# A change to a kernel

A Trainium2 kernel in raw Bass. Each change is traced through the code before it is run; then its result is given, and at the end why.

## The inputs

From the reference program:

~~~python
D_MODEL = 1024
BATCH = 1
SEQ = 512
DEPTH = 1
M_HEADS = 4
M_V_DIM = 128
M_QK_DIM = 64
M_CHUNK = 64
A_HEADS = 8
A_HEAD_DIM = 64
WINDOWS = (128, 512, 2048)
DILATIONS = (1, 4, 16)
ROT_DIM = A_HEAD_DIM // 4
ROPE_THETA = 500000.0
MIX_WIDTH = M_HEADS * M_V_DIM + A_HEADS * A_HEAD_DIM
IN_SPLITS = (M_HEADS * M_QK_DIM, M_HEADS * M_QK_DIM, M_HEADS * M_V_DIM, M_HEADS * M_V_DIM,
             4 * M_HEADS, A_HEADS * A_HEAD_DIM, A_HEADS * A_HEAD_DIM, A_HEADS * A_HEAD_DIM)
IN_COLS = sum(IN_SPLITS)
D_FF = 2816
N_MOD = 9
HALF_STEP = 0.5
EPS = 1e-6
NEG_INF = -1e30
DEPTH_2 = 2
RMS_EPS = 1e-6
LN_EPS = 1e-5
MIX_WIDTH_2 = D_MODEL
POOL_WIDTH = MIX_WIDTH_2 // 2
POOL_WINDOWS = (2, 4, 8, 16)
POOL_GROUPS = len(POOL_WINDOWS)
POOL_GROUP_DIM = POOL_WIDTH // POOL_GROUPS
SSM_WIDTH = MIX_WIDTH_2 - POOL_WIDTH
SSM_GROUP_DIM = 16
SSM_GROUPS = SSM_WIDTH // SSM_GROUP_DIM
SSM_STATE = 64
DT_MIN = 0.001
DT_MAX = 0.1
CONV_CHANNELS = D_MODEL
CONV_KERNEL = 31
def setup_inputs(seed=0):
    out = dict(first_inputs(seed))
    for name, value in second_inputs(seed + 1).items():
        if name != "x":
            out[name + "_2"] = value
    return out
def setup_inputs(seed=0):
    import zlib
    import numpy as np
    out = dict(_drawn_inputs(seed))
    spreads = {}
    factors = {'g_ffn1': 8.0,
     'g_mix': 7.428,
     'g_q': 8.0,
     'g_k': 8.0,
     'g_mh': 64.0,
     'g_ffn2': 8.0,
     'pool_scale_2': 3.244,
     'ssm_log_dt_2': 19.77,
     'ssm_a_re_2': 64.0,
     'ssm_a_im_2': 19.319,
     'ssm_b_re_2': 30.32,
     'ssm_b_im_2': 29.632,
     'ssm_c_re_2': 30.032,
     'ssm_c_im_2': 30.176,
     'conv_b_2': 4.371,
     'conv_ln_g_2': 2.742,
     'conv_ln_b_2': 8.0}
    for name, (base, spread) in spreads.items():
        noise = np.random.default_rng([zlib.crc32(name.encode()), seed]).standard_normal(out[name].shape)
        drawn = base * np.exp(spread * noise) if base else spread * noise
        out[name] = __import__('jax').numpy.asarray(drawn.astype(out[name].dtype))
    for name, factor in factors.items():
        out[name] = (out[name] * factor).astype(out[name].dtype)
    return out
~~~

## The kernel

This version passes the check below. Parts that the changes do not touch are left out, as marked.

~~~python
from contextlib import ExitStack
import numpy as np
import concourse.bass as bass
from concourse import mybir
F32 = mybir.dt.float32
F32R = mybir.dt.float32r
ALU = mybir.AluOpType
ACT = mybir.ActivationFunctionType
P = 128
S = 512
D = 1024
KT = D // P
ST = S // P
FF = 2816
HALF = FF // P // 2
RING = 4
EPS = 1e-6
T_MIX = 6 * HALF
T_OUT = T_MIX + 25
T_FFN = [0, T_OUT + KT]
# ... lines 21 to 29 left out
N_FIN, N_EVEN, N_ODD, N_LAST = 3, 4, 5, 6
# ... lines 31 to 49 left out
TAPS = 31
PE_TAPS = [0] * 6 + [8, 9]
POOL_TAPS = [13] * 6 + [11, 8]
DVE_TAPS = [TAPS - 1 - p - q for p, q in zip(POOL_TAPS, PE_TAPS)]
# ... lines 54 to 71 left out
G_MH, POOL_SC, D_SKIP, G_Q, G_K, GATE_B, N_COLS = 88, 92, 96, 100, 101, 102, 103
# ... lines 73 to 77 left out
ADA_ORDER = [1, 0]
def constants():
# ... lines 80 to 85 left out
    half = DH // 8
# ... lines 87 to 95 left out
    heads = np.kron(np.eye(2, dtype=f), np.ones((DH, DH), f))
# ... lines 97 to 99 left out
        pick[4 + h, GR + h] = pick[12 + h, GR + 32 + h] = 1
    edge = np.stack([w / np.minimum(np.arange(16) + 1.0, w) for w in (2, 4, 8, 16)]).astype(f)
# ... lines 102 to 110 stand in the diff
    eng.wait_ge(sem, value)
def rounds(eng, first, last, body, peel=False):
    if peel:
        body(first)
        first += 1
    if first < last:
# ... lines 117 to 122 left out
def build_program(nc, a, out):
    ctx = ExitStack()
    with ctx:
        place = [(nc.sbuf_base + 31) // 32 * 32]
        at_of = {}
# ... lines 128 to 133 left out
        def sem(name):
            return ctx.enter_context(nc.semaphore(name))
        xT = sb("xT", [P, KT, S])
        h_hi = sb("h_hi", [P, KT, S], F32R)
        h_lo = sb("h_lo", [P, KT, S], F32R)
        a_hi = sb("a_hi", [P, HALF * S], F32R)
        a_lo = sb("a_lo", [P, HALF * S], F32R)
        w_hi = sb("w_hi", [P, RING, KT, P], F32R)
        w_lo = sb("w_lo", [P, RING, KT, P], F32R)
        w_in = sb("w_stage", [P, RING, KT, P])
        ident = sb("ident", [P, P])
        ones = sb("ones", [P, P])
        cols = sb("cols", [P, N_COLS])
        bada = sb("bada", [P, 72])
        mod = sb("mod", [P, 72])
        gs = sb("gs", [P, 3 * KT])
        gate = sb("gate", [P, 3 * KT])
        cs = sb("cs", [P, KT])
        eps = sb("eps", [P, 1])
        rs = sb("rs", [P, S])
        sq = sb("sq", [P, 2, S])
        tmp = sb("tmp", [P, 2, S])
        tmp2 = sb("tmp2", [P, 2, S])
        mx = sb("mx", [P, 4, 4 * AH])
        gg = sb("gg", [P, KT])
        rcol = sb("rcol", [P, ST])
        hn = [tmp[:, 0], tmp[:, 1], tmp2[:, 0], tmp2[:, 1]]
        arena = place[0]
        def region(start, size):
            at = [start]
            def put(name, shape, dt=F32):
                off = at_of[name] = at[0]
                at[0] += (4 * int(np.prod(shape[1:])) + 31) // 32 * 32
                assert at[0] <= start + size, (name, at[0] - start - size)
                return nc.alloc_sbuf_tensor_at(name, shape, dt, offset=off)
            return put
        H_AT = at_of["h_hi"]
        put = region(arena, nc.sbuf_usable_end - arena)
# ... lines 172 to 181 left out
        put = region(at_of["a_hi"] + KT * S * 4, 3 * S * 4)
# ... lines 183 to 185 left out
        put = region(at_of["a_lo"] + KT * S * 4, 3 * S * 4)
# ... lines 187 to 200 left out
        put = region(at_of["a_hi"], 2 * MH * S * 4)
        bm = put("bm", [P, 4, S])
        e_m = put("e_m", [P, 4, S])
        put = region(at_of["a_lo"], 2 * MH * S * 4)
        hm = put("hm", [P, MH, ST, P])
        dg = put("dg", [P, 2, 2, ST, P])
        put = region(at_of["a_hi"] + 2 * MH * S * 4, 2 * S * 4)
# ... lines 208 to 212 left out
        put = region(H_AT, 2 * KT * S * 4)
        pt_a = put("pt_a", [P, 4, 2, ST, 2 * P])
        put = region(arena, nc.sbuf_usable_end - arena)
# ... lines 216 to 234 left out
        put = region(arena, nc.sbuf_usable_end - arena)
# ... lines 236 to 242 left out
        put = region(at_of["a_hi"] + 4 * S * 4, 3 * S * 4)
        pads = put("pads", [P, 2, 16 + S])
        put = region(at_of["a_hi"] + 7 * S * 4, 4 * S * 4)
        zs = put("zs", [P, 4, S])
        put = region(at_of["a_lo"] + 4 * S * 4, 7 * S * 4)
# ... lines 248 to 254 left out
        put = region(arena, nc.sbuf_usable_end - arena)
# ... lines 256 to 263 left out
        put = region(arena, nc.sbuf_usable_end - arena)
        o_rows = put("o_rows", [P, ST, D])
        put = region(at_of["a_lo"] + 2 * S * 4, 6 * S * 4)
        dgc = put("dgc", [P, sum(PE_TAPS), P])
        put = region(at_of["a_hi"] + KT * S * 4, 3 * S * 4)
        lsq = put("lsq", [P, 2, S])
        m0n = put("m0n", [P, S])
# ... lines 271 to 276 stand in the diff
        rows = sb("rows", [P, P])
        rows2 = sb("rows2", [P, P])
        ps = [ctx.enter_context(nc.psum_tensor(f"ps{i}", [P, S], F32)) for i in range(8)]
        w_loaded = [sem(f"w_loaded{i}") for i in range(RING)]
        w_hi_ready = sem("w_hi_ready")
        w_split = sem("w_split")
        w_used = sem("w_used")
# ... lines 284 to 290 stand in the diff
        sq_added, even_added, fin_chain, z_ready, pair_read = sem("sq_added"), sem("even_added"), sem("fin_chain"), sem("z_ready"), sem("pair_read")
        gs_ready = sem("gs_ready")
        hn_ready, h_hi_ready, h_ready = sem("hn_ready"), sem("h_hi_ready"), sem("h_ready")
        shift_sum, lead_ready = sem("shift_sum"), sem("lead_ready")
        silu_ready, prod_ready, a_hi_ready, a_ready = sem("silu_ready"), sem("prod_ready"), sem("a_hi_ready"), sem("a_ready")
# ... lines 296 to 336 left out
        def sublayer(sub):
            return gs[:, sub * KT:(sub + 1) * KT], mod[:, 3 * sub * KT:(3 * sub + 1) * KT]
# ... lines 339 to 348 left out
        @block.sync
        def _(sp):
            sp.wait_ge(zeroed, 1)
            sp.dma_start(rows[C_C:C_C + KT, :], a["c"].rearrange("a (r q) -> (a r) q", q=P)).then_inc(c_in, 16)
            sp.dma_start(ident[:], a["ident"]).then_inc(c_in, 16)
            sp.dma_start(x_rows[:], a["x"][0].rearrange("(t p) d -> p t d", p=P)).then_inc(x_in, 16)
            for name, at, n in ROWS[1:]:
                src = a[name]
                src = src.rearrange("a b -> (a b)") if len(src.shape) == 2 else src
                sp.dma_start(rows[at:at + n, :], src.rearrange("(r q) -> r q", q=P)).then_inc(const_in, 16)
            for name, at in (("g_q", G_Q), ("g_k", G_K)):
                for k in range(2):
                    sp.dma_start(rows[at:at + 1, 64 * k:64 * k + 64], a[name]).then_inc(const_in, 16)
            sp.dma_start(rows[GATE_B:GATE_B + 1, 0:16],
                         a["gate_bias"].rearrange("o g h -> o (g h)")).then_inc(const_in, 16)
            sp.dma_start(rows2[0:72], a["b_ada"][0].rearrange("(r q) -> r q", q=P)).then_inc(const_in, 16)
            def load(i, c, src):
                upto(sp, w_split, i * RING + (c - RING + 1))
                sp.dma_start(w_in[:, c % RING], src).then_inc(w_loaded[c % RING], 16)
# ... lines 368 to 381 stand in the diff
                        for j in range(4):
                            load(i, t0 + 2 * HALF + j, rows_of(w_dn[n], i * 4 + (f0 + j)))
                    rounds(sp, 0, 2, down)
# ... lines 385 to 387 left out
            for n, (what, _, at) in enumerate(IN_TILES):
                if what == "gates":
                    sp.wait_ge(w_split, T_MIX - RING + 1)
                    sp.dma_start(w_in[:, T_MIX % RING, :, 0:16], cols_of(a["w_in"][0], at, 16)) \
# ... lines 392 to 398 stand in the diff
            ffn(1)
            for n in range(EVEN_IN):
                load(0, T_EVEN + n, cols_of(a["even_w_in_2"][0], EVEN_TILES[n] * P))
            for q in range(4):
                sp.wait_ge(w_split, T_GLU + q - RING + 1)
                sp.dma_start(w_in[:, (T_GLU + q) % RING].rearrange("p (k m) q -> p k (m q)", m=2),
# ... lines 405 to 412 left out
            for c in range(ST):
                sp.wait_ge(out_copied[0], c + 1 if c < ST - 1 else ST + 1)
                sp.wait_ge(out_copied[1], min(c + 1, ST - 1))
                at = slice(c * 2 * P, (c + 1) * 2 * P)
                sp.dma_start(out.rearrange("(t p) d -> p t d", p=P)[:, :, at], o_rows[:, :, at]).then_inc(out_stored, 16)
            sp.wait_ge(out_stored, 16 * ST)
        @block.gpsimd
        def _(pool):
# ... lines 421 to 433 stand in the diff
                for kt in range(KT):
                    ada_load(j, j, kt)
            pool.wait_ge(prod_ready, 2 * HALF)
            pool.wait_ge(ada_done, 9 * KT)
            pool.memset(vm[:, :, :, P:P + 1], 1.0).then_inc(zeroed, 1)
            for tile, name in ((swap, "swap"), (head_ones, "head_ones")):
                pool.dma_start(tile[:], a[name]).then_inc(mix_const, 16)
            pool.wait_ge(w_used, T_MIX)
# ... lines 442 to 479 left out
                def link(ins):
                    count[0] += 1
                    ins.then_inc(pool_self, 1)
                    pool.wait_ge(pool_self, count[0])
# ... lines 484 to 637 left out
            even_mixer()
            odd_mixer()
# ... lines 640 to 646 stand in the diff
                act.activation(w_hi[:, c % RING], w_in[:, c % RING], ACT.Copy).then_inc(w_hi_ready, 1)
            def square(n, kt):
                if n == 0:
                    upto(act, sq_used, kt - 1)
                    act.activation(sq[:, kt % 2], xT[:, kt], ACT.Square).then_inc(sq_ready, 1)
# ... lines 652 to 656 left out
                act.activation(rs[:] if kt == 0 else sq[:, kt % 2], xT[:, kt], ACT.Square).then_inc(sq_ready, 1)
            def two_squares(kt):
# ... lines 659 to 664 left out
                act.activation(rs[:] if kt == 0 else ring[:, 0], xT[:, kt], ACT.Square).then_inc(sq_ready, 1)
                act.activation(tmp[:, 0] if kt == 0 else ring[:, 1], xT[:, kt], ACT.Square,
                               scale=cols[:, G_FINAL + kt:G_FINAL + kt + 1]).then_inc(sq_ready, 1)
            def scaled_hi(kt, g):
                act.activation(h_hi[:, kt], xT[:, kt], ACT.Copy, scale=g[:, kt:kt + 1]).then_inc(h_hi_ready, 1)
            def norm_rs(n):
                if n == 0:
                    act.preload_act_table_set("natural_log_exp_and_others")
# ... lines 673 to 679 stand in the diff
                act.wait_ge(sq_used, SUMMED[N_FIN])
                act.activation(tmp2[:, 0], ps[0][:], ACT.Ln, bias=eps[:], scale=1.0 / D).then_inc(ln_ready, 1)
                act.wait_ge(ln_ready, N_FIN + 1)
                act.activation(tmp2[:, 1], tmp2[:, 0], ACT.Exp, scale=-1.0).then_inc(fin_chain, 1)
                act.wait_ge(fin_chain, 1)
                act.activation(tmp2[:, 0], tmp2[:, 0], ACT.Exp, scale=-0.5).then_inc(rs_ready, 1)
                act.wait_ge(fin_chain, 2)
                act.activation(tmp2[:, 1], tmp2[:, 1], ACT.Ln, bias=eps[:], scale=1.0 / D).then_inc(ln_ready, 1)
                act.wait_ge(ln_ready, N_EVEN + 1)
                act.activation(tmp2[:, 1], tmp2[:, 1], ACT.Exp, scale=-0.5).then_inc(rs_ready, 1)
# ... lines 690 to 710 stand in the diff
                            act.activation(tmp[:, f % 2], ps[2 * (f % 2)][:], ACT.Silu).then_inc(silu_ready, 1)
                        act.wait_ge(prod_ready, i * 2 + (F0 + f + 1))
                        act.activation(a_hi[:, bass.ds(i * (2 * S) + f * S, S)], tmp2[:, f % 2], ACT.Copy) \
# ... lines 714 to 724 left out
                    if half == 1:
# ... lines 726 to 728 left out
                        for kt in range(KT):
                            act.wait_ge(x_new, X_FFN[n] + KT + kt + 1)
                            if norm_after == N_FIN:
                                if kt == 0:
                                    act.wait_ge(gs_ready, 4)
                                scaled_hi(kt, gg)
                                two_squares(kt)
                            else:
                                square(norm_after, kt)
                                scaled_hi(kt, gs[:, KT:2 * KT])
                    hi(0, t1 + 12)
            for kt in range(KT + 1):
                if kt < KT:
                    act.wait_ge(x_t, kt + 1)
                    act.activation(xT[:, kt], ps[kt][:], ACT.Copy).then_inc(x_ready, 1)
# ... lines 744 to 754 stand in the diff
                what, t, _ = IN_TILES[n]
                bank = ps[n % 4 if n < FIRST else n % 2]
                if n:
                    hi(0, T_MIX + n + 2)
                act.wait_ge(w_used, T_MIX + n + 1)
                if what == "mq":
                    act.activation(mq[:, t], bank[:], ACT.Copy).then_inc(proj_read, 1)
                elif what == "mk":
                    act.activation(mk[:, t], bank[:], ACT.Copy, scale=0.125).then_inc(proj_read, 1)
                elif what in ("aq", "ak"):
# ... lines 765 to 767 left out
                    act.activation(tmp2[:, qk % 2], bank[:], ACT.Square).then_inc(proj_read, 1)
# ... lines 769 to 893 left out
            def even_mixer():
# ... lines 895 to 928 left out
                for q in range(4):
                    hi(0, T_GLU + q + 2)
                    act.wait_ge(w_used, T_GLU + q // 2 * 2 + 2)
                    upto(act, glu_read, q - 1)
                    act.activation(tmp[:, q % 2], ps[[6, 7, 2, 3][q]][:], ACT.Tanh, scale=0.5).then_inc(glu_t, 1)
                    act.wait_ge(gp_ready, q + 1)
                    act.activation(a_hi[:, (4 + q) * S:(5 + q) * S], tmp2[:, q % 2], ACT.Copy).then_inc(mix_hi, 1)
            def pool_hi(g):
                act.wait_ge(pp_ready, g + 1)
                act.activation(a_hi[:, g * S:(g + 1) * S], zp[g], ACT.Copy).then_inc(mix_hi, 1)
            def y_half(t):
                act.wait_ge(yc_done, 3)
                act.wait_ge(y_ready, t + 1)
                act.activation(y_hi[:, t], us[:, t], ACT.Copy).then_inc(yh_ready, 1)
            def odd_mixer():
                for n in range(2):
                    hi(0, T_ODD + n + 2)
                norm_rs(N_ODD)
# ... lines 947 to 953 stand in the diff
                act.wait_ge(odd_read, 1)
                act.activation(tmp[:, 0], tmp[:, 0], ACT.Tanh, scale=0.5).then_inc(odd_read, 1)
                for n in range(1, 3 * KT):
                    if n >= 2:
                        hi(0, T_ODD + n + 2)
                    act.wait_ge(w_used, T_ODD + n + 1)
                    t = n // 3
                    if n % 3 == 0:
                        upto(act, g_ready, t - 1)
                        act.activation(tmp[:, t % 2], ps[n % 4][:], ACT.Tanh, scale=0.5).then_inc(odd_read, 1)
                    if n % 3 == 2:
                        act.activation(zo[:, t], ps[n % 4][:], ACT.Silu).then_inc(odd_read, 1)
                        first_tap(t)
                    if n == 9:
                        act.wait_ge(mean_sum, 1)
                        act.activation(m0n[:], ps[6][:], ACT.Copy, scale=-1.0 / P).then_inc(m0_ready, 1)
# ... lines 970 to 996 left out
                for t in range(KT + 1):
                    if t >= 3 and T_OOUT + t + 1 < T_END:
                        hi(0, T_OOUT + t + 1)
                    if t < KT:
                        act.wait_ge(cn_ready, t + 1)
                        upto(act, yo_ready, t - 1)
                        act.activation(tmp[:, t % 2], cv[:, t], ACT.Silu, scale=cols[:, LN_G + t:LN_G + t + 1],
                                       bias=cols[:, LN_B + t:LN_B + t + 1]).then_inc(cs_ready, 1)
# ... lines 1005 to 1016 left out
            def first_tap(t):
                act.wait_ge(g_ready, t + 1)
                upto(act, cv_ready, t - 1)
                act.activation(pacc[:, t % 2], gb[:, t % 2, 0:S], ACT.Identity, scale=cw[:, t, 0:1],
                               bias=cols[:, CONV_B + t:CONV_B + t + 1]).then_inc(tap_ready, 1)
# ... lines 1022 to 1038 left out
            for kt in (1, 3, 5):
                act.wait_ge(out_t, kt + 1)
                for st in range(ST):
                    ins = act.activation(o_rows[:, st, kt * P:(kt + 1) * P], ps[kt][:, st * P:(st + 1) * P], ACT.Copy,
                                         scale=rcol[:, st:st + 1])
                ins.then_inc(out_copied[1], 1)
        @block.vector
        def _(dve):
            chain = [0]
            mo_done = [0] * MH
            def link(ins):
                chain[0] += 1
                ins.then_inc(dve_self, 1)
                dve.wait_ge(dve_self, chain[0])
            def lo(i, c):
                dve.wait_ge(w_hi_ready, i * RING + (c + 1))
                dve.tensor_tensor(w_lo[:, c % RING], w_in[:, c % RING], w_hi[:, c % RING].bitcast(F32),
                                  ALU.subtract).then_inc(w_split, 1)
            def ada_add(q, kt):
                acc = ada_sum_of(q)
                dve.wait_ge(ada_in[kt], q * 16 + 16)
                if kt == 0:
                    if not (isinstance(q, int) and q < 2):
                        dve.wait_ge(ada_sum, q)
                    dve.tensor_scalar(acc, ada_w[:, 0], cs[:, 0:1], None, ALU.mult).then_inc(ada_done, 1)
                else:
                    dve.wait_ge(ada_done, q * KT + kt)
                    dve.scalar_tensor_tensor(acc, ada_w[:, kt], cs[:, kt:kt + 1], acc,
                                             ALU.mult, ALU.add).then_inc(ada_done, 1)
            def ada_col(q, j):
                dve.wait_ge(ada_sum, q + 1)
                dve.tensor_tensor(mod[:, bass.ds(j * KT, KT)], ps[7][:, 0:KT], bada[:, bass.ds(j * KT, KT)],
                                  ALU.add).then_inc(mod_ready, 1)
            def scale_cols(sub, g):
                at = (3 * sub + 1) * KT
                dve.scalar_tensor_tensor(gs[:, sub * KT:(sub + 1) * KT], mod[:, at:at + KT], 1.0,
                                         cols[:, g:g + KT], ALU.add, ALU.mult).then_inc(gs_ready, 1)
            def modulate(n, m, scale, shift):
# ... lines 1077 to 1088 stand in the diff
                        dve.scalar_tensor_tensor(h_lo[:, j], hn[j % 4], shift[:, j:j + 1],
                                                 h_hi[:, j].bitcast(F32), ALU.add, ALU.subtract).then_inc(h_ready, 1)
            def add_square(n, kt):
                if 1 <= kt < KT - 1:
                    dve.wait_ge(sq_ready, squares(n, kt))
                    acc, src = rs[:], (sq if kt % 2 else tmp2)[:, 0] if n == N_FIN else sq[:, kt % 2]
# ... lines 1095 to 1099 left out
            def scaled_lo(m, kt, g):
                dve.wait_ge(h_hi_ready, m * KT + kt + 1)
                dve.scalar_tensor_tensor(h_lo[:, kt], xT[:, kt], g[:, kt:kt + 1], h_hi[:, kt].bitcast(F32),
                                         ALU.mult, ALU.subtract).then_inc(h_ready, 1)
            def ffn(n, sub, ada, aside=None):
# ... lines 1105 to 1119 stand in the diff
                            .then_inc(a_ready, 1)
                    def two(i, q):
                        hidden(i, 1, q)
                        hidden(i, 2, q)
                        if q is not None:
                            ada_col(q, q)
# ... lines 1126 to 1133 left out
                    if ada and half == 0:
                        dve.wait_ge(mod_ready, 3)
# ... lines 1136 to 1146 left out
                    for kt in range(KT):
                        if kt < KT - 1:
                            dve.wait_ge(down_done, (2 * n + half) * (KT - 1) + kt + 1)
                        else:
                            dve.wait_ge(w_used, t1 + HALF)
# ... lines 1152 to 1155 left out
                        if half and n == 0:
                            add_square(1, kt - 1)
                            if kt:
                                scaled_lo(H_LEAD[1], kt - 1, gs[:, KT:2 * KT])
                        if half and n == 1 and kt:
                            add_square(N_FIN, kt - 1)
                            scaled_lo(H_EVEN, kt - 1, gg)
# ... lines 1163 to 1187 stand in the diff
                dve.wait_ge(v_t, v + 1)
                if v == 4:
                    dve.wait_ge(qk_done, 8)
                dve.tensor_copy(dst, ps[bank][:].rearrange("p (t q) -> p t q", q=P)).then_inc(v_done, 1)
            def project_posts():
                for n in range(FIRST + 1):
                    if n < FIRST:
                        what, t, _ = IN_TILES[n]
                        if n:
# ... lines 1197 to 1207 stand in the diff
                        keep_v(n - 6, 4 + n % 2)
                    if n >= 1 and IN_TILES[n - 1][0] == "mo":
# ... lines 1210 to 1385 left out
            def project_out(t0, gates, norm_after, bank0=1):
                h_at, scale = (H_ODD, cols[:, G_ODD:G_ODD + KT]) if norm_after == N_ODD else (H_LEAD[2], gs[:, 2 * KT:3 * KT])
# ... lines 1388 to 1566 left out
            def odd_mixer():
# ... lines 1568 to 1591 left out
                def taps(t, third):
                    first = TAPS - DVE_TAPS[t]
# ... lines 1594 to 1626 left out
                for n in range(3 * KT + 3):
                    if 2 <= n < 3 * KT:
                        lo(0, T_ODD + n + 2)
# ... lines 1630 to 1636 stand in the diff
                        merge(t - 2)
                    if n == 9:
                        centre(0)
                        centre(1)
                    if n % 3 == 1 and 1 < n < 3 * KT:
                        dve.wait_ge(w_used, T_ODD + n + 1)
# ... lines 1643 to 1658 left out
                dve.scalar_tensor_tensor(lsq[:, 0], ps[7][:], 1.0 / D, lsq[:, 0], ALU.mult, ALU.subtract).then_inc(lr_ready, 1)
# ... lines 1660 to 1662 left out
                for t in range(KT + 2):
                    if t < KT:
                        if t >= 2:
                            link(deviate(t))
                        dve.tensor_tensor(cv[:, t], cv[:, t], rs[:], ALU.mult).then_inc(cn_ready, 1)
                    if 1 <= t <= KT:
                        dve.wait_ge(cs_ready, t)
                        dve.tensor_tensor(zo[:, t - 1], tmp[:, (t - 1) % 2], zo[:, t - 1], ALU.mult).then_inc(yo_ready, 1)
                    if t >= 2:
                        dve.wait_ge(mix_hi, 2 * KT + t - 1)
                        at = slice((t - 2) * S, (t - 1) * S)
                        dve.tensor_tensor(a_lo[:, at], zo[:, t - 2], a_hi[:, at].bitcast(F32), ALU.subtract) \
                            .then_inc(mix_ready, 1)
# ... lines 1676 to 1682 stand in the diff
            ffn(1, 2, False, set_up)
            even_mixer()
            project_out(T_EOUT, None, N_ODD, 4)
            odd_mixer()
            for n in range(KT):
                if n < KT - 1:
                    dve.wait_ge(out_done, n + 1)
                else:
                    dve.wait_ge(w_used, T_END)
# ... lines 1692 to 1694 left out
            for kt in (0, 2, 4, 6, 7):
                dve.wait_ge(out_t, kt + 1)
                dve.tensor_tensor(o_rows[:, :, kt * P:(kt + 1) * P], ps[kt % 7][:].rearrange("p (t q) -> p t q", q=P),
                                  rcol[:].unsqueeze(2).to_broadcast([P, ST, P]), ALU.mult).then_inc(out_copied[0], 1)
        @block.tensor
        def _(pe):
            pe.wait_ge(c_in, 32)
            pe.wait_ge(zeroed, 3)
            pe.transpose(ps[7][:, 0:KT], rows[C_C:C_C + KT, :], ident[0:KT, 0:KT]).then_inc(cols_t, 1)
# ... lines 1704 to 1710 stand in the diff
            pe.wait_ge(const_in, 16 * (len(ROWS) - 1 + 4 + 1 + 1))
            pe.wait_ge(x_ready, 3)
            pe.transpose(ps[1][:, 0:N_COLS], rows[0:N_COLS, :], ident[0:N_COLS, 0:N_COLS]).then_inc(cols_t, 1)
# ... lines 1714 to 1720 stand in the diff
                    pe.wait_ge(even_added, KT - 2)
                else:
                    pe.wait_ge(sq_added, added(n, KT - 2))
                pe.wait_ge(sq_ready, squares(n, KT - 1))
                pe.matmul(ps[bank][:], ones[:], acc, start=True, stop=False)
# ... lines 1726 to 1731 stand in the diff
                                   start=True, stop=True)
                mm.then_inc(ada_sum, 1)
            def three(bank, slot, k, rhs_hi, rhs_lo, start, stop):
                pe.matmul(bank, w_hi[:, slot, k], rhs_hi, start=start, stop=False, skip_group_check=True)
                pe.matmul(bank, w_hi[:, slot, k], rhs_lo, start=False, stop=False, skip_group_check=True)
                return pe.matmul(bank, w_lo[:, slot, k], rhs_hi, start=False, stop=stop, skip_group_check=True)
            def project(i, c, bank):
                pe.wait_ge(w_split, i * RING + (c + 1))
                for k in range(KT):
                    mm = three(ps[bank][:], c % RING, k, h_hi[:, k], h_lo[:, k], k == 0, k == KT - 1)
                mm.then_inc(w_used, 1)
            def lead(m, c, shift, n_out=P):
                pe.wait_ge(w_split, c + 1)
                for k in range(KT):
                    if k == 3:
                        norm_total(m, 1, rs[:]).then_inc(sq_used, 1)
                    pe.wait_ge(h_ready, H_LEAD[m] * KT + k + 1)
                    mm = three(ps[0][:], c % RING, k, h_hi[:, k], h_lo[:, k], k == 0, k == KT - 1)
                    mm.then_inc(pair_read if k < KT - 1 else w_used, 1)
                for k in range(KT):
# ... lines 1752 to 1757 stand in the diff
                    pe.wait_ge(h_ready, h_from + k + 1)
                    for j in range(2):
                        mm = three(ps[bank0 + j][:], (c + j) % RING, k, h_hi[:, k], h_lo[:, k], k == 0, k == KT - 1)
                        if k == KT - 1:
                            mm.then_inc(w_used, 1)
            def ffn(n, norm_before, norm_after, ada, aside=None):
                for half in range(2):
# ... lines 1765 to 1770 stand in the diff
                            return
                        upto(pe, prod_ready, i * 2 + (F0 + f - 1))
                        for j in range(2):
                            project(i, t0 + 2 * f + j, 2 * (f % 2) + j)
                    def two(i, q):
                        hidden(i, 1)
                        hidden(i, 2)
                        if q is not None:
                            ada_reduce(q)
                    if half:
                        pe.wait_ge(x_new, before + 2)
                        hidden(0, 0)
                        pe.wait_ge(x_new, before + KT)
# ... lines 1784 to 1790 stand in the diff
                        rounds(pe, with_ada, HALF // 2, lambda i: two(i, None))
                    else:
# ... lines 1793 to 1796 left out
                    pe.wait_ge(prod_ready, F0 + HALF)
                    if ada:
                        pe.wait_ge(mod_ready, [7, 9][half])
                    for j in range(8):
                        pe.wait_ge(w_split, t1 + j + 1)
# ... lines 1802 to 1805 left out
                        mm.then_inc(w_used, 1)
                    pe.wait_ge(w_split, t1 + HALF)
                    pe.wait_ge(a_ready, F0 + HALF)
                    for kt in range(KT):
                        for j in range(8, HALF):
                            mm = three(ps[kt][:], (t1 + j) % RING, kt, a_hi[:, j * S:(j + 1) * S],
                                       a_lo[:, j * S:(j + 1) * S], False, j == HALF - 1)
                            if kt == KT - 1:
                                mm.then_inc(w_used, 1)
                        if kt < KT - 1:
# ... lines 1816 to 1827 stand in the diff
                upto(pe, v_done, v - 1 if bank > 2 else v)
                for st in range(ST):
                    mm = pe.transpose(ps[bank][:, st * P:(st + 1) * P], sq[:, v % 2, st * P:(st + 1) * P], ident[:])
# ... lines 1831 to 1858 left out
            def mlstm():
# ... lines 1860 to 1870 left out
                def sums(i):
                    d = i // 4
# ... lines 1873 to 1879 stand in the diff
                        pe.wait_ge(p_ready, 2 * i + r + 1)
                        for tt in range(a0 // P, a1 // P):
# ... lines 1882 to 1886 left out
                def parts_of_tiles(first):
                    for j in range(first, first + PER_STEP // 2):
                        m, k = divmod(j, KT)
                        n = FIRST + m
                        if k == 0:
                            pe.wait_ge(w_split, T_MIX + n + 1)
# ... lines 1893 to 2141 left out
            def odd_mixer():
# ... lines 2143 to 2145 left out
                def pe_taps(t):
                    first = of_tiles(PE_TAPS, t)
# ... lines 2148 to 2273 left out
~~~

## The check

Each version is built for the chip and then run in the instruction-level simulator with its race detector on. The run must end, and the outputs must be finite and agree with the reference within bounds. A version can fail by a data race, a semaphore race, a deadlock, NaN or inf, wrong values, a read of memory that it has not written, or a refusal by the build. The simulator fills memory that was never written with NaN and refuses most reads of bytes that still belong to an earlier tile. The race detector takes semaphore waits and drains, with what follows from them, as order. Queue order serves between TensorE's matmuls and transposes, except in the row-tile case below; on another engine it does not order a compute instruction's write after an earlier compute instruction's read, whatever the distance. It also counts as data races, when nothing orders them, two engines on one PSUM bank and 32-partition quadrant, reads included; two matmuls from different row tiles of one tiling mode into one bank and quadrant; and two Pool instructions in which different Q7 cores both read or both write the same 16 partitions, the cores being counted from each operand's start partition. A wait on an engine's compute instruction covers its earlier compute instructions. Most reads of SBUF or PSUM bytes last written under another tensor's name are refused, padding included.

## Change 1, to the kernel above

~~~diff
--- before.py
+++ after.py
@@ -102,9 +102,9 @@
     return {"pool_edge": np.ascontiguousarray(np.broadcast_to(edge, (P, 4, 16))), "ident": np.eye(P, dtype=f), "ln_count": ln_count, "causal": causal,
             "rope_cos": np.tile(cos, (2, 1)), "rope_sin": np.tile(sin, (2, 1)),
             "swap": swap, "head_ones": heads, "pick": pick}
-H_LEAD, H_NORM, H_EVEN, H_ODD = [None, 1, 3], [0, 2, 4], 5, 6
+H_LEAD, H_NORM, H_EVEN, H_ODD = [0, 2, 4], [1, 3, 5], 6, 7
 def read_by_lead(m, k):
-    return ([None, 0, 1][m] * (KT - 1)) + k + 1
+    return m * (KT - 1) + k + 1
 def upto(eng, sem, value):
     if isinstance(value, int) and value <= 0:
         return
@@ -271,6 +271,8 @@
         mats_d = nc.dram_tensor("mats_d", [4, P, SEC, MAT * P], F32).ap()
         put = region(at_of["a_hi"], HALF * S * 4)
         x_rows = put("x_rows", [P, ST, D])
+        put = region(at_of["a_lo"] + KT * S * 4, S * 4)
+        cs_wide = put("cs_wide", [P, KT, 32])
         ada_w = sb("ada_w", [P, KT, D])
         ada_acc = sb("ada_acc", [P, D])
         ada_acc1 = sb("ada_acc1", [P, D])
@@ -284,7 +286,7 @@
         c_in = sem("c_in")
         const_in, x_in, zeroed = sem("const_in"), sem("x_in"), sem("zeroed")
         cols_t, cols_ready = sem("cols_t"), sem("cols_ready")
-        x_t, x_ready, silu_c = sem("x_t"), sem("x_ready"), sem("silu_c")
+        x_t, x_ready, c_ready = sem("x_t"), sem("x_ready"), sem("c_ready")
         ada_in = [sem(f"ada_in{i}") for i in range(KT)]
         ada_done, ada_sum, mod_ready = sem("ada_done"), sem("ada_sum"), sem("mod_ready")
         sq_ready, sq_used, ln_ready, rs_ready = sem("sq_ready"), sem("sq_used"), sem("ln_ready"), sem("rs_ready")
@@ -368,14 +370,16 @@
             def ffn(n):
                 for half in range(2):
                     t0, f0 = T_FFN[n] + half * 3 * HALF, half * HALF
+                    if t0 == 0:
+                        sp.wait_ge(ada_in[5], 16)
                     for j in range(2):
                         load(0, t0 + j, cols_of(w_gu[n], f0 * P + j * FF))
-                    if t0 == 0:
-                        sp.wait_ge(ada_done, 2 * KT - 2)
                     def pair_of_hidden(i):
                         for j in range(4):
-                            if n == 1 and isinstance(i, int) and j == 2:
-                                sp.wait_ge(shift_sum, 2)
+                            if t0 == 0 and isinstance(i, int) and j == 1:
+                                sp.wait_ge(ada_in[3], 32)
+                            if isinstance(i, int) and j == 2:
+                                sp.wait_ge(shift_sum, [1, 3][n])
                             load(i, t0 + 2 + j, cols_of(w_gu[n], i * (2 * P) + (f0 + 1 + j // 2) * P + j % 2 * FF))
                     rounds(sp, 0, HALF // 2, pair_of_hidden, peel=(half == 0))
                     def down(i):
@@ -392,7 +396,7 @@
                         .then_inc(w_loaded[T_MIX % RING], 16)
                 else:
                     if n == RING:
-                        sp.wait_ge(shift_sum, 1)
+                        sp.wait_ge(shift_sum, 2)
                     load(0, T_MIX + n, cols_of(a["w_in"][0], at))
             for n in range(KT):
                 load(0, T_OUT + n, cols_of(a["w_out"][0], n * P))
@@ -421,13 +425,17 @@
             pool.memset(rows[:], 0.0).then_inc(zeroed, 1)
             pool.memset(ones[:], 1.0).then_inc(zeroed, 1)
             pool.memset(eps[:], EPS).then_inc(zeroed, 1)
+            pool.memset(cs_wide[:], 0.0).then_inc(zeroed, 1)
             def ada_load(q, j, kt):
                 upto(pool, ada_done, q * KT + (kt - KT + 1))
                 pool.dma_start(ada_w[:, kt], a["w_ada"][0][kt * P:(kt + 1) * P, bass.ds(j * D, D)]) \
                     .then_inc(ada_in[kt], 16)
-            for q in range(2):
-                for kt in range(KT):
-                    ada_load(q, ADA_ORDER[q], kt)
+            pool.wait_ge(c_in, 32)
+            for kt in range(KT):
+                ada_load(0, ADA_ORDER[0], kt)
+            pool.wait_ge(ada_in[KT - 1], 16)
+            for kt in range(KT):
+                ada_load(1, ADA_ORDER[1], kt)
             for c in range(2):
                 pool.wait_ge(w_loaded[c], 16)
             with pool.Fori(2, 9) as j:
@@ -640,7 +648,9 @@
         @block.scalar
         def _(act):
             act.wait_ge(cols_t, 1)
-            act.activation(cs[:], ps[7][:, 0:KT], ACT.Silu).then_inc(silu_c, 1)
+            act.activation(cs[:], ps[7][:, 0:KT], ACT.Silu).then_inc(c_ready, 1)
+            act.wait_ge(zeroed, 4)
+            act.activation(cs_wide[:, :, 0], ps[7][:, 0:KT], ACT.Silu).then_inc(c_ready, 1)
             def hi(i, c):
                 act.wait_ge(w_loaded[c % RING], i * 16 + (c // RING + 1) * 16)
                 upto(act, w_used, i * RING + (c - RING + 1))
@@ -673,7 +683,7 @@
                     act.wait_ge(sq_used, KT)
                 else:
                     act.wait_ge(sq_used, SUMMED[n])
-                act.activation(rs[:], ps[{0: 0, N_ODD: 3}.get(n, 1)][:], ACT.Ln, bias=eps[:], scale=1.0 / D).then_inc(ln_ready, 1)
+                act.activation(rs[:], ps[{0: 3, N_ODD: 3}.get(n, 1)][:], ACT.Ln, bias=eps[:], scale=1.0 / D).then_inc(ln_ready, 1)
                 act.wait_ge(ln_ready, n + 1)
                 act.activation(rs[:], rs[:], ACT.Exp, scale=-0.5).then_inc(rs_ready, 1)
             def final_and_even_rs():
@@ -690,21 +700,21 @@
             def modulate(m, shift):
                 for kt in range(KT):
                     act.wait_ge(hn_ready, m * KT + kt + 1)
-                    if m and kt < KT - 1:
+                    if kt < KT - 1:
                         act.wait_ge(pair_read, read_by_lead(m, kt))
-                    elif m:
-                        act.wait_ge(w_used, [None, T_MIX, T_FFN[1]][m] + 1)
+                    else:
+                        act.wait_ge(w_used, [1, T_MIX, T_FFN[1]][m] + 1)
                     act.activation(h_hi[:, kt], hn[kt % 4], ACT.Identity, bias=shift[:, kt:kt + 1]) \
                         .then_inc(h_hi_ready, 1)
             def ffn(n, norm_after, aside=None):
                 for half in range(2):
                     t0, F0 = T_FFN[n] + half * 3 * HALF, (2 * n + half) * HALF
                     def hidden(i, f):
-                        led = n == 1 and half == 0 and f == 0
-                        for j in range(led, 2):
+                        led = half == 0 and f == 0
+                        for j in range([2, 1][n] if led else 0, 2):
                             hi(i, t0 + 2 * f + 2 + j)
                         if led:
-                            act.wait_ge(lead_ready, 2)
+                            act.wait_ge(lead_ready, [1, 4][n])
                             act.activation(tmp[:, 0], tmp[:, 0], ACT.Silu, bias=rcol[:, 0:1]).then_inc(silu_ready, 1)
                         else:
                             act.wait_ge(w_used, i * 4 + (t0 + 2 * f + 1))
@@ -744,11 +754,19 @@
                 if kt:
                     act.wait_ge(x_ready, kt)
                     square(0, kt - 1)
-            for c in range(2):
-                hi(0, c)
+            hi(0, 0)
+            act.wait_ge(gs_ready, 1)
+            scaled_hi(0, gs)
+            hi(0, 1)
+            for kt in range(1, KT):
+                scaled_hi(kt, gs)
             norm_rs(0)
+            hi(0, 2)
+            act.wait_ge(ada_done, 2 * KT)
+            for half in range(2):
+                act.activation(ada_acc1[:, half * S:(half + 1) * S], ps[5 + half][:], ACT.Copy).then_inc(c_ready, 1)
+            hi(0, 3)
             act.wait_ge(mod_ready, 2)
-            act.wait_ge(gs_ready, 1)
             modulate(0, sublayer(0)[1])
             ffn(0, 1)
             def take(n, qk, v):
@@ -947,7 +965,7 @@
                 for kt in range(KT):
                     act.wait_ge(hn_ready, 3 * KT + kt + 1)
                     if kt < KT - 1:
-                        act.wait_ge(pair_read, 2 * (KT - 1) + kt + 1)
+                        act.wait_ge(pair_read, read_by_lead(3, kt))
                     else:
                         act.wait_ge(w_used, T_ODD + 2)
                     act.activation(h_hi[:, kt], cv[:, 4 + kt % 4], ACT.Copy).then_inc(h_hi_ready, 1)
@@ -1077,12 +1095,20 @@
                 if m:
                     lo(0, [None, T_MIX, T_FFN[1]][m] + 2)
                 dve.wait_ge(rs_ready, n + 1)
+                if n == 0:
+                    lo(0, 2)
                 for kt in range(KT + 2):
                     if kt < KT:
                         if kt >= 4:
                             dve.wait_ge(h_ready, H_NORM[m] * KT + kt - 3)
                         dve.scalar_tensor_tensor(hn[kt % 4], xT[:, kt], scale[:, kt:kt + 1], rs[:],
                                                  ALU.mult, ALU.mult).then_inc(hn_ready, 1)
+                    if n == 0 and kt < 2:
+                        continue
+                    if n == 0 and kt == 2:
+                        ada_col(1, ADA_ORDER[1])
+                        lo(0, 3)
+                        dve.wait_ge(mod_ready, 2)
                     if kt >= 2:
                         j = kt - 2
                         dve.wait_ge(h_hi_ready, H_NORM[m] * KT + j + 1)
@@ -1105,15 +1131,21 @@
                 for half in range(2):
                     t0, F0 = T_FFN[n] + half * 3 * HALF, (2 * n + half) * HALF
                     def hidden(i, f, q=None):
-                        for j in range(n == 1 and half == 0 and f == 0, 2):
+                        led = half == 0 and f == 0
+                        for j in range([2, 1][n] if led else 0, 2):
                             lo(i, t0 + 2 * f + 2 + j)
                             if q is not None:
                                 for k in range(2):
                                     ada_add(q, 4 * (f - 1) + 2 * j + k)
                         dve.wait_ge(silu_ready, i * 2 + (F0 + f + 1))
                         dve.wait_ge(w_used, i * 4 + (t0 + 2 * f + 2))
-                        dve.tensor_tensor(tmp2[:, f % 2], tmp[:, f % 2], ps[2 * (f % 2) + 1][:], ALU.mult) \
-                            .then_inc(prod_ready, 1)
+                        if led and n == 0:
+                            dve.wait_ge(lead_ready, 2)
+                            dve.scalar_tensor_tensor(tmp2[:, 0], sq[:, 0], rcol[:, 1:2], tmp[:, 0],
+                                                     ALU.add, ALU.mult).then_inc(prod_ready, 1)
+                        else:
+                            dve.tensor_tensor(tmp2[:, f % 2], tmp[:, f % 2], ps[2 * (f % 2) + 1][:], ALU.mult) \
+                                .then_inc(prod_ready, 1)
                         dve.wait_ge(a_hi_ready, i * 2 + (F0 + f + 1))
                         at = bass.ds(i * (2 * S) + f * S, S)
                         dve.tensor_tensor(a_lo[:, at], tmp2[:, f % 2], a_hi[:, at].bitcast(F32), ALU.subtract) \
@@ -1163,25 +1195,30 @@
                     if half:
                         scaled_lo(*[(H_LEAD[1], KT - 1, gs[:, KT:2 * KT]), (H_EVEN, KT - 1, gg)][n])
                     lo(0, t1 + 12)
-            dve.wait_ge(silu_c, 1)
-            for q in range(2):
-                for kt in range(KT):
-                    ada_add(q, kt)
-                    if q == 1 and kt == 0:
-                        dve.wait_ge(cols_t, 2)
-                        dve.tensor_copy(cols[:], ps[1][:, 0:N_COLS]).then_inc(cols_ready, 1)
-                        dve.wait_ge(cols_t, 3)
-                        dve.tensor_copy(bada[:], ps[2][:, 0:72]).then_inc(cols_ready, 1)
-                        dve.wait_ge(cols_ready, 2)
-                    if q == 1 and kt == KT // 2:
-                        ada_col(0, ADA_ORDER[0])
-            lo(0, 0)
-            lo(0, 1)
-            ada_col(1, ADA_ORDER[1])
-            dve.wait_ge(mod_ready, 2)
+            dve.wait_ge(c_ready, 1)
+            for kt in range(KT):
+                ada_add(0, kt)
+            dve.wait_ge(cols_t, 2)
+            dve.tensor_copy(cols[:], ps[1][:, 0:N_COLS]).then_inc(cols_ready, 1)
+            dve.wait_ge(cols_t, 3)
+            dve.tensor_copy(bada[:], ps[2][:, 0:72]).then_inc(cols_ready, 1)
+            dve.wait_ge(cols_ready, 2)
+            ada_col(0, ADA_ORDER[0])
+            dve.wait_ge(mod_ready, 1)
             scale_cols(0, G_FFN1)
             dve.wait_ge(gs_ready, 1)
+            lo(0, 0)
+            scaled_lo(H_LEAD[0], 0, gs)
+            lo(0, 1)
+            for kt in range(1, KT):
+                scaled_lo(H_LEAD[0], kt, gs)
             modulate(0, 0, *sublayer(0))
+            dve.wait_ge(shift_sum, 1)
+            link(dve.tensor_copy(rcol[:, 0:2], ps[7][:, KT:KT + 2]))
+            dve.wait_ge(h_ready, (H_NORM[0] + 1) * KT)
+            dve.tensor_tensor(tmp[:, 0], ps[0][:], rs[:], ALU.mult).then_inc(lead_ready, 1)
+            dve.wait_ge(sq_used, KT)
+            dve.tensor_tensor(sq[:, 0], ps[1][:], rs[:], ALU.mult).then_inc(lead_ready, 1)
             ffn(0, 0, True)
             def keep_v(v, bank):
                 dst = vm[:, :, v, 0:P] if v < 4 else va[:, :, (v - 4) * P:(v - 3) * P]
@@ -1197,11 +1234,11 @@
                             lo(0, T_MIX + n + 2)
                         if what == "gates":
                             dve.wait_ge(w_used, T_MIX + n + 1)
-                            dve.wait_ge(shift_sum, 1)
+                            dve.wait_ge(shift_sum, 2)
                             dve.tensor_tensor(g16[:], ps[0][0:16, :], rs[0:16, :], ALU.mult).then_inc(lead_ready, 1)
                             link(dve.tensor_tensor(cols[0:16, GATE_B:GATE_B + 1], ps[7][0:16, 0:1],
                                                    cols[0:16, GATE_B:GATE_B + 1], ALU.add))
-                            dve.wait_ge(lead_ready, 1)
+                            dve.wait_ge(lead_ready, 3)
                             dve.tensor_scalar(g16[:], g16[:], cols[0:16, GATE_B:GATE_B + 1], None,
                                               ALU.add).then_inc(g16_ready, 1)
                     if n >= 1 and IN_TILES[n - 1][0] == "mv":
@@ -1630,7 +1667,7 @@
                     t = n // 3
                     if n == 1:
                         dve.wait_ge(odd_read, 2)
-                        dve.wait_ge(pair_read, 2 * (KT - 1) + KT)
+                        dve.wait_ge(pair_read, 3 * (KT - 1) + KT)
                         dve.scalar_tensor_tensor(gb[:, 0, TAPS - 1:], tmp[:, 0], 1.0, gb[:, 0, TAPS - 1:],
                                                  ALU.add, ALU.mult).then_inc(g_ready, 1)
                     if n % 3 == 0 and t >= 2:
@@ -1676,7 +1713,7 @@
                     if t >= 3 and T_OOUT + t + 1 < T_END:
                         lo(0, T_OOUT + t + 1)
             modulate(2, 2, *sublayer(2))
-            dve.wait_ge(shift_sum, 2)
+            dve.wait_ge(shift_sum, 3)
             link(dve.tensor_copy(rcol[:, 0:1], ps[7][:, 0:1]))
             dve.wait_ge(h_ready, (H_NORM[2] + 1) * KT)
             dve.tensor_tensor(tmp[:, 0], ps[0][:], rs[:], ALU.mult).then_inc(lead_ready, 1)
@@ -1704,7 +1741,7 @@
             pe.wait_ge(x_in, 16)
             for kt in range(KT):
                 if kt == KT - 1:
-                    pe.wait_ge(silu_c, 1)
+                    pe.wait_ge(c_ready, 2)
                 for st in range(ST):
                     mm = pe.transpose(ps[kt][:, st * P:(st + 1) * P], x_rows[:, st, kt * P:(kt + 1) * P], ident[:])
                 mm.then_inc(x_t, 1)
@@ -1714,7 +1751,7 @@
             pe.transpose(ps[2][:, 0:72], rows2[0:72, :], ident[0:72, 0:72]).then_inc(cols_t, 1)
             def norm_sum(n, kt):
                 pe.wait_ge(sq_ready, n * KT + kt + 1)
-                pe.matmul(ps[0][:], ones[:], sq[:, kt % 2], start=(kt == 0), stop=(kt == KT - 1)) \
+                pe.matmul(ps[3][:], ones[:], sq[:, kt % 2], start=(kt == 0), stop=(kt == KT - 1)) \
                     .then_inc(sq_used, 1)
             def norm_total(n, bank, acc):
                 if n == N_EVEN:
@@ -1726,6 +1763,8 @@
                 return pe.matmul(ps[bank][:], ones[:], sq[:, 0 if n == N_FIN else (KT - 1) % 2], start=False, stop=True)
             def ada_reduce(q):
                 pe.wait_ge(ada_done, q * KT + KT)
+                if isinstance(q, int) and q == 1:
+                    pe.wait_ge(c_ready, 4)
                 upto(pe, mod_ready, q)
                 for nt in range(KT):
                     mm = pe.matmul(ps[7][:, nt:nt + 1], ada_sum_of(q)[:, nt * P:(nt + 1) * P], ones[:, 0:1],
@@ -1752,6 +1791,37 @@
                     mm = pe.matmul(ps[7][0:n_out, 0:1], w_in[:, c % RING, k, 0:n_out], shift[:, k:k + 1],
                                    start=(k == 0), stop=(k == KT - 1))
                 mm.then_inc(shift_sum, 1)
+            def ada_rows(first):
+                for kt in range(first, first + 4):
+                    pe.wait_ge(ada_in[kt], 32)
+                for half in range(2):
+                    for g in range(4):
+                        mm = pe.matmul(ps[5 + half][32 * g:32 * g + 32, :], cs_wide[:, first + g],
+                                       ada_w[:, first + g, half * S:(half + 1) * S], start=(first == 0), stop=(first == 4),
+                                       skip_group_check=True)
+                mm.then_inc(ada_done, 4)
+            def lead_pair():
+                for k in range(KT):
+                    pe.wait_ge(h_ready, H_LEAD[0] * KT + k + 1)
+                    for j in range(2):
+                        if k == 0:
+                            pe.wait_ge(w_split, j + 1)
+                        mm = three(ps[j][:], j, k, h_hi[:, k], h_lo[:, k], k == 0, k == KT - 1)
+                        if k == KT - 1:
+                            mm.then_inc(w_used, 1)
+                    if k < KT - 1:
+                        mm.then_inc(pair_read, 1)
+                    if k == 3:
+                        ada_rows(0)
+                    if k == 6:
+                        ada_rows(4)
+                ada_reduce(1)
+                pe.wait_ge(mod_ready, 2)
+                for j in range(2):
+                    for k in range(KT):
+                        mm = pe.matmul(ps[7][:, KT + j:KT + j + 1], w_in[:, j, k], sublayer(0)[1][:, k:k + 1],
+                                       start=(k == 0), stop=(k == KT - 1))
+                mm.then_inc(shift_sum, 1)
             def project_pair(c, h_from, bank0=0):
                 pe.wait_ge(w_split, c + 2)
                 for k in range(KT):
@@ -1765,6 +1835,9 @@
                     t0, F0 = T_FFN[n] + half * 3 * HALF, (2 * n + half) * HALF
                     before = X_FFN[n]
                     def hidden(i, f):
+                        if t0 == 0 and f == 1 and isinstance(i, int) and i == 0:
+                            project_pair(2, H_NORM[0] * KT, 2)
+                            return
                         if n == 1 and half == 0 and f == 1 and isinstance(i, int) and i == 0:
                             project_pair(t0 + 1, H_NORM[2] * KT, 1)
                             project(0, t0 + 3, 3)
@@ -1784,7 +1857,7 @@
                     elif n:
                         lead(2, t0, sublayer(2)[1])
                     else:
-                        project_pair(t0, 0)
+                        lead_pair()
                     with_ada = [HALF // 2, 2][half] if ada else 0
                     rounds(pe, 0, with_ada, lambda i: two(i, i + [2, 7][half]), peel=(t0 == 0))
                     if aside is None:
@@ -1816,12 +1889,11 @@
                             mm.then_inc(down_done, 1)
             for kt in range(KT):
                 if kt == 0:
-                    pe.wait_ge(x_ready, 1)
+                    pe.wait_ge(x_ready, 4)
                 norm_sum(0, kt)
             pe.wait_ge(x_ready, KT)
             pe.wait_ge(cols_ready, 2)
             ada_reduce(0)
-            ada_reduce(1)
             ffn(0, 0, 1, True)
             def turn_v(v, n, bank):
                 pe.wait_ge(proj_read, n)
@@ -1873,7 +1945,7 @@
                     st, a0, a1 = SPANS[d % 2][i % 4]
                     if i == 0:
                         pe.wait_ge(gcol_ready, 1)
-                        pe.wait_ge(zeroed, 4)
+                        pe.wait_ge(zeroed, 5)
                     if i % 4 == 0:
                         upto(pe, num_ready, 2 * d)
                     for r in range(2):
~~~

### Trace

1. Hunks in order.
- `H_LEAD`, `H_NORM`, `H_EVEN`, `H_ODD`, `read_by_lead`: renumbering of `h_ready`, `h_hi_ready`, `pair_read`.
- `cs_wide` [P,8,32] placed at `a_lo` + KT*S*4.
- `silu_c` becomes `c_ready`.
- SP: waits on `ada_in[5]`, `ada_in[3]`, `shift_sum`.
- Pool: a memset of `cs_wide` (`zeroed`), `c_in` and `ada_in[7]` waits.
- ACT: second Silu, `norm_rs` bank ps[3], `modulate(0)` waits, led `hidden`, start-up order with copies ps[5], ps[6] to `ada_acc1`.
- DVE: `modulate` n==0 branches, led product from `sq[:, 0]`, `rcol[:, 0:2]`, new start-up, shifted counts.
- PE: `norm_sum` in ps[3], `ada_rows`, `lead_pair`, `project_pair(2, ...)`, `zeroed` 5.

2. `cs_wide` bytes. The region is 2048 B, and the tile needs 8*32*4 = 1024 B. `a_lo` is 11*2048 B, so offset 8*2048 is inside it; `x_rows` is in `a_hi`. Pool's memset writes all of it and is the fourth printed `zeroed` increment (rows, ones, eps, `cs_wide`); ACT's `act.wait_ge(zeroed, 4)` precedes the strided write of `[:, :, 0]`. PE has `pe.wait_ge(c_ready, 2)` before its eighth transpose, so its later read is covered through ACT. The `vm` memset becomes the fifth and PE waits 5. `a_lo[:, 8*S..]` is written at hidden tile 8, long after the lead. That closes.

3. ps[7] at the start. Both Silu instructions read ps[7][:,0:8]; the transpose into ps[7] waits for both. `ada_reduce(0)` follows `pe.wait_ge(x_ready, KT)`.

4. Does `norm_sum` waiting for `x_ready` 4 deadlock with ACT? ACT trip 3 copies xT[3] (`x_ready` 4), then `square(2)` waits `sq_used` 1. Trips 1 and 2 call `square(0)` and `square(1)`, which wait for nothing positive. Hence PE starts after the copy in trip 3, and ps[3] has been emptied by then. Closed by `pe.wait_ge(x_ready, 4)`.

5. `ada_done` by two engines. DVE gives 1..8 for q=0. PE adds 4 at the end of each `ada_rows`, giving 12 and 16. PE gets there only after `h_ready`, which follows `ada_col(0, ...)`, after all eight adds; the increments are ordered. For j=2, Pool's `ada_load` waits for 9+kt: kt 0..3 want 9..12 (met by the first four slots' matmuls), kt 4..7 want 13..16. DVE's q=2 adds wait `ada_sum` 2, after `ada_reduce(1)` saw 16. No wait can be met by a wrong increment. For q=1, Pool waits kt+1, and DVE has read that slot. The Trainium skill's overview speaks of compute semaphores incrementing by 1; `mm.then_inc(ada_done, 4)` adds 4 in one go. Whether the builder objects is not shown; the page contrasts it with the 16 of DMAs.

6. `ada_in` waits. SP's `ada_in[3]` 32: the third load of slot 3 needs `ada_done` 12, hence PE has already seen 32. The 16 of `ada_in[5]` and `ada_in[7]` is likewise complete only by the first load; each slot's second load follows DVE's own wait for 16. No two transfers of one semaphore overlap.

7. `ada_rows` numbers. For half 0/1 and g 0..3 the output is ps[5+half], partitions 32g..32g+31, 512 columns: one bank. K=128, M=32. Start is True for first=0 in each quadrant; the PSUM page of the Trainium skill says the clear covers the bank × the quadrants written, so four open groups in one bank do not disturb each other. They share one row tile, so no row-tile conflict exists. first=4 accumulates. Column 0 of each block is silu(c), the rest zero, so partitions 0, 32, 64, 96 hold partial sums and all 128 are written. ACT copies both halves after `ada_done` 16; `ada_reduce(1)` waits `c_ready` 4 and sums partitions with ones. That the function `ada_sum_of(1)` returns `ada_acc1` is in lines left out. Start partitions 0/32/64/96 are the ones the TensorE page names.

8. Start-up progress. DVE: adds, cols, `ada_col(0)`, `gs`, `lo(0,0)`, `scaled_lo` 0, `lo(0,1)`, `scaled_lo` 1..7 (`h_ready` 8). ACT: hi 0, waits `gs_ready`, scaled_hi 0, hi 1, scaled_hi 1..7, `norm_rs(0)`, hi 2, waits 16, copies, hi 3. PE: k=0 needs `h_ready` 1, `w_split` 1 then 2; k=3 and k=6 run `ada_rows`; then `ada_reduce(1)`, and the wait for `mod_ready` 2. DVE in `modulate`: `rs_ready`, `lo(0,2)`, hn 0, 1, 2, then `ada_col(1, ...)`. SP has loaded tiles 0 and 1, tile 2, and tile 3 after `ada_in[3]` 32, none of which needs PE's lead. No cycle.

9. Overwrites of `h_hi`. ACT tile kt<7 waits `pair_read` kt+1, given on the second matmul's last pass of k=kt; tile 7 waits `w_used` 2. DVE's `h_lo` write waits `h_hi_ready` 8+j+1 behind that. In the skipped trips 0 and 1 no h_lo is due; trip 2 does j=0, trip 4 waits `h_ready` 9 before reusing hn[0], trip 9 does j=7. All eight are made.

10. Shift sums. PE writes ps[7] columns 8 and 9 only after `mod_ready` 2, when DVE has read columns 0..7. They read `w_in` slots 0 and 1; SP's reload of slot 0 as tile 4 waits `shift_sum` 1. Next ps[7] write is `ada_reduce(2)`: its `mod_ready` 2 is already met, so could it collide with DVE's copy to `rcol`? It needs `ada_done` 24, whose increments DVE makes after that copy. Closed.

11. Led product. `tmp[:,0] = ps[0]*rs` follows `h_ready` 16; `sq[:,0] = ps[1]*rs` follows `sq_used` 8. ACT waits `lead_ready` 1, and `rcol` was linked earlier. DVE waits `silu_ready` 1 and `lead_ready` 2, then (sq + rcol1) * tmp. That is the right form: scaled rows times rs plus the projected shift. PE's tile at f=2 rewrites ps[0], ps[1] only after `prod_ready` 1, and the f=1 pair uses ps[2], ps[3], where the Ln has read ps[3] before `rs_ready`, hence before `h_ready` 9.

12. Weight tiles. Led `hidden` for n=0 splits none since 0..3 are done; f=1 splits 4 and 5. `project_pair(2, 8, 2)` waits `w_split` 4 and gives `w_used` 3 and 4, as ACT and DVE expect. hi(0,4) waits `w_used` 1.

13. Shifted counts. `shift_sum`: 1 lead_pair, 2 lead(1), 3 lead(2); waits 1, 2, 3 match. `lead_ready`: 2, gates 3, ffn(1) 4. `pair_read` gains 7: odd waits 22.. and 29. H numbers gain 8 throughout.

14. Weighing. No race, cycle or wrong value was found on the printed lines. The riskiest new access is PE's column-tiled accumulation into ps[5], ps[6] and ACT's read, closed by `act.wait_ge(ada_done, 2 * KT)`. The remaining doubt is the increment of 4 and the unseen `ada_sum_of`. The forecast is a pass.

Verdict before the run: it passes the check (chance of passing: 80 in 100).

### Result

The version passed the check. It also gave the right result on a Trainium2 chip.

## Why change 1 passed

A near version failed with a semaphore race:

~~~text
SemaphoreRace: Pool (I-828) waits for semaphore $109 x_in >= 16, which can be met by SP (I-150) (incremented it to 16) and also by SP (I-151) (incremented it to 32): on hardware the wait may pass after either.
~~~

From that version to this one:

~~~diff
--- before.py
+++ after.py
@@ -354,6 +354,5 @@
             sp.dma_start(rows[C_C:C_C + KT, :], a["c"].rearrange("a (r q) -> (a r) q", q=P)).then_inc(c_in, 16)
             sp.dma_start(ident[:], a["ident"]).then_inc(c_in, 16)
-            for half in (slice(0, 2), slice(2, 4)):
-                sp.dma_start(x_rows[:, half], a["x"][0].rearrange("(t p) d -> p t d", p=P)[:, half]).then_inc(x_in, 16)
+            sp.dma_start(x_rows[:], a["x"][0].rearrange("(t p) d -> p t d", p=P)).then_inc(x_in, 16)
             for name, at, n in ROWS[1:]:
                 src = a[name]
@@ -432,5 +431,5 @@
                 pool.dma_start(ada_w[:, kt], a["w_ada"][0][kt * P:(kt + 1) * P, bass.ds(j * D, D)]) \
                     .then_inc(ada_in[kt], 16)
-            pool.wait_ge(x_in, 16)
+            pool.wait_ge(c_in, 32)
             for kt in range(KT):
                 ada_load(0, ADA_ORDER[0], kt)
@@ -685,5 +684,5 @@
                 else:
                     act.wait_ge(sq_used, SUMMED[n])
-                act.activation(rs[:], ps[{0: 4, N_ODD: 3}.get(n, 1)][:], ACT.Ln, bias=eps[:], scale=1.0 / D).then_inc(ln_ready, 1)
+                act.activation(rs[:], ps[{0: 3, N_ODD: 3}.get(n, 1)][:], ACT.Ln, bias=eps[:], scale=1.0 / D).then_inc(ln_ready, 1)
                 act.wait_ge(ln_ready, n + 1)
                 act.activation(rs[:], rs[:], ACT.Exp, scale=-0.5).then_inc(rs_ready, 1)
@@ -1740,5 +1739,5 @@
             pe.wait_ge(zeroed, 3)
             pe.transpose(ps[7][:, 0:KT], rows[C_C:C_C + KT, :], ident[0:KT, 0:KT]).then_inc(cols_t, 1)
-            pe.wait_ge(x_in, 32)
+            pe.wait_ge(x_in, 16)
             for kt in range(KT):
                 if kt == KT - 1:
@@ -1753,5 +1752,5 @@
             def norm_sum(n, kt):
                 pe.wait_ge(sq_ready, n * KT + kt + 1)
-                pe.matmul(ps[4][:], ones[:], sq[:, kt % 2], start=(kt == 0), stop=(kt == KT - 1)) \
+                pe.matmul(ps[3][:], ones[:], sq[:, kt % 2], start=(kt == 0), stop=(kt == KT - 1)) \
                     .then_inc(sq_used, 1)
             def norm_total(n, bank, acc):
@@ -1891,5 +1890,5 @@
             for kt in range(KT):
                 if kt == 0:
-                    pe.wait_ge(x_ready, 5)
+                    pe.wait_ge(x_ready, 4)
                 norm_sum(0, kt)
             pe.wait_ge(x_ready, KT)
~~~

The new Pool line is the easy place to break: `pool.wait_ge(c_in, 32)` holds the first `ada_w` loads behind SP transfers. SP puts two DMAs on `c_in`, for `rows[C_C:C_C + KT, :]` and `ident`, 16 each. Only both together make 32, so one state satisfies the wait.

The near version split `x_rows` into two DMAs, each with `.then_inc(x_in, 16)`, and had Pool wait `x_in` at 16. The message names Pool I-828 and SP I-150 and I-151: 16 can be met by either transfer. The deciding rule is the message's, and the Trainium skill's DMA page gives the hardware ground: two DMAs in flight on one semaphore mix their engine completions, so a partial count does not tell which bytes have landed. PE's 32 there was the full count, hence sound. Here one DMA fills `x_rows`, so PE's 16 is the full count too.

On the printed lines that Pool wait guards no bytes Pool uses; it likely only paces the loads, so the near version's effect on a chip is doubtful, and no chip run of it is shown.

The other new shared count, `ada_done`, is ordered: PE's two additions of 4 come only after `h_ready`, behind `ada_col(0, ADA_ORDER[0])` and DVE's first eight increments.

The trace in hindsight. Steps 5 and 6 did most of the deciding, showing that `ada_done` (8, 12, 16) and `ada_in` (16, 32) never have rival increments; steps 8 to 12 closed the cycle and overwrite risks. The omission is the `c_in` wait: step 1 lists it and no later step counts its 16 + 16 = 32, although the near version failed at the Pool wait in that place, there on `x_in`. The result settles two doubts: the builder accepts `mm.then_inc(ada_done, 4)`, and the chip run came out right with it. Steps 5 and 7 left that increment and the unprinted `ada_sum_of` open; the right values support `ada_sum_of(1)` being `ada_acc1`.

To carry over. When a change adds a wait on a semaphore that several DMAs increment, or splits one DMA into several on one semaphore, check that every increment the awaited value does not count is ordered after the wait or after the increments that it counts.
